# A change to a kernel

A Trainium2 kernel in Tile for eight cores. Each change is traced through the code before it is run; then its result is given, and at the end why.

## The inputs

From the reference program:

~~~python
D_MODEL = 1024
BATCH = 1
SEQ = 512
DEPTH = 2
HEAD_DIM = 64
N_SB_HEADS = 12
SB_WIDTH = N_SB_HEADS * HEAD_DIM
N_MEM_HEADS = 4
MEM_WIDTH = N_MEM_HEADS * HEAD_DIM
MEM_TOKENS = 256
MIX_WIDTH = SB_WIDTH + MEM_WIDTH
POOL_WINDOWS = (2, 4, 8, 16)
N_POOL_GROUPS = len(POOL_WINDOWS)
POOL_WIDTH = SB_WIDTH
POOL_GROUP = POOL_WIDTH // N_POOL_GROUPS
D_FF = -(-8 * D_MODEL // (3 * 256)) * 256
SB_BLOCK = 128
N_A_LAYERS = DEPTH // 2
N_B_LAYERS = DEPTH - N_A_LAYERS
EPS = 1e-6
kernel_name = "yoco_pool_stickbreak_hybrid"
_drawn_inputs = setup_float32
def setup_float32(seed: int = 0) -> dict:
    key = jax.random.key(0)
    ks = jax.random.split(key, 24)
    f32 = jnp.float32
    out_gain = (2.0 * DEPTH) ** -0.5
    def w(k, shape, fan_in, gain=1.0):
        return jax.random.normal(k, shape, f32) * (gain * fan_in ** -0.5)
    def g(k, shape):
        return 1.0 + 0.05 * jax.random.normal(k, shape, f32)
    na, nb = N_A_LAYERS, N_B_LAYERS
    return {
        "x": jax.random.normal(ks[0], (BATCH, SEQ, D_MODEL), f32),
        "mem": jax.random.normal(ks[1], (BATCH, MEM_TOKENS, D_MODEL), f32),
        "mem_norm": g(ks[2], (D_MODEL,)),
        "a_norm_mix": g(ks[3], (na, D_MODEL)),
        "a_w_in": w(ks[4], (na, D_MODEL, MIX_WIDTH), D_MODEL),
        "a_w_group": w(ks[5], (na, N_POOL_GROUPS, POOL_GROUP, POOL_GROUP), POOL_GROUP),
        "a_scale": g(ks[6], (na, POOL_WIDTH)),
        "a_w_mem_kv": w(ks[7], (na, D_MODEL, 2 * MEM_WIDTH), D_MODEL),
        "a_w_out": w(ks[8], (na, MIX_WIDTH, D_MODEL), MIX_WIDTH, out_gain),
        "a_norm_ffn": g(ks[9], (na, D_MODEL)),
        "a_w_gu": w(ks[10], (na, D_MODEL, 2 * D_FF), D_MODEL),
        "a_w_down": w(ks[11], (na, D_FF, D_MODEL), D_FF, out_gain),
        "kv_norm": g(ks[12], (D_MODEL,)),
        "w_kv": w(ks[13], (D_MODEL, 2 * SB_WIDTH), D_MODEL),
        "b_norm_mix": g(ks[14], (nb, D_MODEL)),
        "b_w_q": w(ks[15], (nb, D_MODEL, MIX_WIDTH), D_MODEL),
        "b_w_mem_kv": w(ks[16], (nb, D_MODEL, 2 * MEM_WIDTH), D_MODEL),
        "b_w_out": w(ks[17], (nb, MIX_WIDTH, D_MODEL), MIX_WIDTH, out_gain),
        "b_norm_ffn": g(ks[18], (nb, D_MODEL)),
        "b_w_gu": w(ks[19], (nb, D_MODEL, 2 * D_FF), D_MODEL),
        "b_w_down": w(ks[20], (nb, D_FF, D_MODEL), D_FF, out_gain),
        "final_norm": g(ks[21], (D_MODEL,)),
    }
def setup_float32(seed=0):
    import zlib
    import numpy as np
    out = dict(_drawn_inputs(seed))
    spreads = {}
    factors = {'mem_norm': 8.0,
     'a_norm_mix': 3.14,
     'a_scale': 2.838,
     'a_norm_ffn': 2.81,
     'kv_norm': 4.167,
     'b_norm_mix': 8.0,
     'b_norm_ffn': 3.206}
    for name, (base, spread) in spreads.items():
        noise = np.random.default_rng([zlib.crc32(name.encode()), seed]).standard_normal(out[name].shape)
        drawn = base * np.exp(spread * noise) if base else spread * noise
        out[name] = __import__('jax').numpy.asarray(drawn.astype(out[name].dtype))
    for name, factor in factors.items():
        out[name] = (out[name] * factor).astype(out[name].dtype)
    return out
def setup_inputs():
    return {k: jnp.asarray(v).astype(jnp.bfloat16) for k, v in setup_float32(0).items()}
~~~

## The kernel

This version passes the check below. Parts that the changes do not touch are left out, as marked.

~~~python
import numpy as np
import ml_dtypes
from concourse import mybir
import concourse.bass as bass
BF = mybir.dt.bfloat16
F32 = mybir.dt.float32
HF = mybir.dt.float16
ALU = mybir.AluOpType
ACT = mybir.ActivationFunctionType
AXL = mybir.AxisListType
ALL = [list(range(8))]
AX = ("core_a", "core_b", "hbm")
# ... lines 13 to 15 left out
def input_shard_spec():
    return {"a_w_down": (None, AX, None), "b_w_down": (None, AX, None)}
def _tables():
    bf = ml_dtypes.bfloat16
    common = np.zeros((128, 512), np.float32)
    i = np.arange(128)
    common[:, 0:128] = np.eye(128)
    common[:, 128:256] = -(i[:, None] > i[None, :]).astype(np.float32)
    common[:, 256:384] = -1.0
    common[:, 384:512] = 1.0
    band = np.zeros((8, 128, 400), np.float32)
    mask = np.zeros((8, 128, 16), np.float32)
    for c in range(8):
        g, half = c // 2, c % 2
        w = 2 ** (g + 1)
        t = np.arange(256)
        pos = t + 256 * half
        cnt = np.minimum(pos + 1, w)
        full = np.zeros((272, 256), np.float32)
        for tt in range(256):
            for d in range(w):
                src = tt - d
                if pos[tt] - d >= 0:
                    full[src + 16, tt] += 1.0 / cnt[tt]
            full[tt + 16, tt] -= 1.0
        band[c, :, 0:256] = full[16:144]
        band[c, :, 256:384] = full[144:272, 128:256]
        band[c, 0:16, 384:400] = full[0:16, 0:16]
        q = 16 * c + np.arange(16)
        mask[c] = np.where(i[:, None] < q[None, :], 0.0, NEG)
    return common.astype(bf), band.astype(bf), mask.astype(bf)
def kernel(tc, ins, outs):
    nc = tc.nc
    common_np, band_np, mask_np = _tables()
    common_d = nc.inline_tensor(common_np, name="tbl_common")
    band_d = nc.inline_tensor(band_np, name="tbl_band")
    mask_d = nc.inline_tensor(mask_np, name="tbl_mask")
    V, S, PE, G = nc.vector, nc.scalar, nc.tensor, nc.gpsimd
    def after(dma, inst):
        if inst is not None:
            tc.add_manual_dep(
                dma.ins,
                inst.ins.name,
                mybir.DependencyInfo(mybir.DependencyClass.Sync, mybir.DependencyReason.DATA),
                reason="hold a load back",
            )
    with (
        tc.sbuf_pool(name="wts", bufs=1) as wp,
        tc.sbuf_pool(name="act", bufs=1) as ap,
        tc.sbuf_pool(name="tmp", bufs=2) as tp,
        tc.psum_pool(name="pb", bufs=6) as pb,
        tc.psum_pool(name="psm", bufs=2) as psm,
    ):
        S.preload_act_table_set("natural_log_exp_and_others")
        pid = nc.sync.partition_id()
        grp = pid // 2
        half = pid % 2
        ld = nc.sync.dma_start
        com = wp.tile([128, 512], BF, name="com")
        ident, tri = com[:, 0:128], com[:, 128:256]
        nones, ones = com[:, 256:384], com[:, 384:512]
        vt = wp.tile([64, 128], BF, name="vt")
        V.memset(vt[:], 0.0)
        vecs = ["a_norm_ffn", "kv_norm", "b_norm_mix", "b_norm_ffn", "final_norm"]
        fgb = wp.tile([128, 16], BF, name="fgb")
        x = ins["x"][0]
        front = wp.tile([128, 8192], BF, name="front", tag="wq")
        xt = [front[:, 1024 * t : 1024 * t + 1024] for t in range(2)]
        mt = [front[:, 2048 + 1024 * t : 3072 + 1024 * t] for t in range(2)]
        wkvm = front[:, 4096:6144].rearrange("p (k a n) -> p k a n", k=8, a=4)
        halo = front[0:16, 6144:7168]
        xe = front[0:64, 7168:8192]
        front2 = wp.tile([128, 8192], BF, name="front2", tag="wo")
        win = front2[:, 0:2560].rearrange("p (k n) -> p k n", k=8)
        woa = front2[:, 2560:4608].rearrange("p (t n) -> p t n", t=2)
        wg = wp.tile([96, 2, 192], BF, name="wg")
        band = wp.tile([128, 400], BF, name="band")
        mask = wp.tile([128, 16], BF, name="mask")
        gu = {}
        wd = {}
# ... lines 96 to 128 stand in the diff
            src = ins[f"{nm}_w_gu"][0].rearrange("(k p) (t n) -> p k t n", p=128, t=2)
            for k in range(8):
                after(ld(out=gu[nm][:, k], in_=src[:, k, :, bass.ds(pid * 352, 352)]), dep if k < 4 else dep2)
            ds = ins[f"{nm}_w_down"][0]
# ... lines 133 to 138 stand in the diff
        V.memset(eps[:], EPS)
        fg = wp.tile([128, 16], F32, name="fg")
        V.tensor_copy(fg[:], fgb[:])
        bc = lambda a, shape: a.unsqueeze(len(a.shape)).to_broadcast(shape)
        stat = ap.tile([128, 5], F32, name="stat")
        rst = ap.tile([128, 5], F32, name="rst")
        xT = ap.tile([128, 8, 256], HF, name="xT", tag="drecv0")
        mT = ap.tile([128, 8, 256], HF, name="mT", tag="drecv1")
        hT = ap.tile([128, 8, 16], HF, name="hT")
        def rms_rows(src, rows, col):
            junk = tp.tile([128, 1024], BF, name="junk", bufs=1)
            S.activation(junk[0:rows], src, ACT.Square, accum_out=stat[0:rows, col : col + 1])
            S.activation(rst[0:rows, col : col + 1], stat[0:rows, col : col + 1], ACT.Ln, bias=eps[0:rows], scale=1.0 / 1024)
            S.activation(rst[0:rows, col : col + 1], rst[0:rows, col : col + 1], ACT.Exp, scale=-0.5)
        def flip(src, rows):
            ps = pb.tile([128, 8, rows], BF, name="big")
            sv = src.rearrange("p (j k) -> p k j", k=8)
            for k in range(8):
# ... lines 157 to 167 stand in the diff
            ps = pb.tile([rows, 256], F32, name="big")
            for k in range(8):
                PE.matmul(ps[:], src[:, k, :], win[:, k, 0:256], start=k == 0, stop=k == 7)
            ut = ap.tile([rows, 256], HF, name=f"u{t}")
# ... lines 172 to 199 stand in the diff
        pview = lambda a: a.rearrange("p (b s i) -> p s b i", b=2, s=8)
        def softmax_rows(ps, scale):
            mx = tp.tile([128, 1], F32, name="mx")
            nb = tp.tile([128, 1], F32, name="nb")
            sm = tp.tile([128, 1], F32, name="smx")
            rs = tp.tile([128, 1], F32, name="rsx")
            e = tp.tile([128, 256], F32, name="esm")
            pn = tp.tile([128, 256], HF, name="pn")
            V.tensor_reduce(mx[:], ps, axis=AXL.X, op=ALU.max)
            V.tensor_scalar(nb[:], mx[:], -scale, None, op0=ALU.mult)
            S.activation(e[:], ps, ACT.Exp, bias=nb[:], scale=scale, accum_out=sm[:])
            V.reciprocal(rs[:], sm[:])
# ... lines 212 to 218 stand in the diff
            for j in range(2):
                PE.transpose(pt[:, j, :], pn[:, 128 * j : 128 * j + 128], id16[:])
# ... lines 221 to 227 stand in the diff
        gains = wp.tile([128, 64], F32, name="gains")
        V.tensor_copy(gains[:], vps[:])
        gain = {n: gains[:, 8 * j : 8 * j + 8] for j, n in enumerate(vecs)}
        pT = ap.tile([96, 2, 256], HF, name="pooledT")
        for c in range(2):
            sl = slice(64 + 96 * c, 160 + 96 * c)
            ps = pb.tile([96, 256], F32, name="big")
            PE.matmul(ps[:], u[0][:, sl], band[:, 0:256], start=True, stop=False)
            PE.matmul(ps[:, 128:256], u[1][:, sl], band[:, 256:384], start=False, stop=False)
            PE.matmul(ps[:, 0:16], u[2][:, sl], band[0:16, 384:400], start=False, stop=True)
            V.tensor_copy(pT[:, c, :], ps[:])
        for t, (d0, dn) in enumerate(((0, 128), (128, 64))):
            ps = pb.tile([dn, 256], F32, name="big")
            for c in range(2):
                PE.matmul(ps[:], wg[:, c, d0 : d0 + dn], pT[:, c, :], start=c == 0, stop=c == 1)
            V.tensor_scalar(sview(slab[0:dn, t]), pview(ps[:]), gains[0:dn, 40 + t : 41 + t], None, op0=ALU.mult)
        xsend = ap.tile([128, 8, 8, 32], HF, name="xsend", tag="dsend0")
        pss = [pb.tile([128, 2, 256], F32, name="big") for _ in range(4)]
        for t in range(2):
            for m in range(8):
                PE.matmul(
                    pss[m // 2][:, m % 2, :], woa[:, t, 128 * m : 128 * m + 128], slab[:, t, :],
                    start=t == 0 and m % 2 == 0, stop=t == 1, skip_group_check=True,
                )
        for m in range(0, 8, 2):
            o = xsend[:, :, m : m + 2, :].rearrange("p s m t -> p m s t")
            i = pss[m // 2].rearrange("p m (s t) -> p m s t", s=8)
            if m % 4 == 0:
                S.activation(o, i, ACT.Copy)
            else:
                V.tensor_copy(o, i)
        xrecv = ap.tile([128, 8, 256], HF, name="xrecv")
        with tc.collective(replica_groups=ALL, shared_outs=[xrecv[:]], sems=1, stream="M") as cc:
            inc = cc.remote_dma_broadcast_einops(
# ... lines 262 to 293 stand in the diff
                inc = cc.remote_dma_broadcast_einops(
                    dst[:], h.rearrange("p k t -> p (k t)"), remote_sem=cc.sems[0], repeat="R p f -> S p R f"
# ... lines 296 to 305 stand in the diff
                    for k in range(8):
# ... lines 307 to 313 stand in the diff
                S.activation(e[0:sz], e[0:sz], ACT.Ln, bias=1.0)
                S.activation(e[0:sz], e[0:sz], ACT.Exp, scale=-1.0)
# ... lines 316 to 321 stand in the diff
                for mm_ in range(2):
                    for j, sz in enumerate(FT):
                        PE.matmul(
                            ps[:, mm_, :], wd[nm][0:sz, j, 128 * (m + mm_) : 128 * (m + mm_) + 128], actT[0:sz, j, :], start=j == 0, stop=j == 2
                        )
                o = dsend[:, :, m : m + 2, :].rearrange("p s m t -> p m s t")
                i = ps.rearrange("p m (s t) -> p m s t", s=8)
                if m % 4 == 0:
                    S.activation(o, i, ACT.Copy)
                else:
                    V.tensor_copy(o, i)
            drecv = ap.tile([128, 8, 256], HF, name=f"drecv{nm}{s}", tag=f"drecv{s}")
            with tc.collective(replica_groups=ALL, shared_outs=[drecv[:]], sems=1, stream=s) as cc:
                inc = cc.remote_dma_broadcast_einops(
# ... lines 336 to 380 stand in the diff
            V.memset(t_[:], 0.0)
            qbd.append(t_)
# ... lines 383 to 412 stand in the diff
            with tc.collective(replica_groups=ALL, shared_outs=[kall[s][:]], sems=1, stream=s) as cc:
                inc = cc.remote_dma_broadcast_einops(
                    kall[s][:], ks.rearrange("p i b m -> p (i b m)"), remote_sem=cc.sems[0], repeat="R p f -> S p R f"
                )
# ... lines 417 to 423 stand in the diff
            for m in range(6):
                PE.transpose(ps[:, 128 * m : 128 * m + 128], vT[:, m, :], id16[:])
            vs = ap.tile([32, 768], HF, name=f"vs{s}")
            V.tensor_copy(vs[:], ps[:])
            for b in range(2):
                vall[2 * s + b] = ap.tile([128, 768], HF, name=f"vall{2 * s + b}")
            with tc.collective(replica_groups=ALL, shared_outs=[vall[2 * s][:], vall[2 * s + 1][:]], sems=1, stream=s) as cc:
                inc = 0
                for b in range(2):
                    inc += cc.remote_dma_broadcast_einops(
                        vall[2 * s + b][:], vs[16 * b : 16 * b + 16, :], remote_sem=cc.sems[0], repeat="R p f -> S (R p) f"
                    )
# ... lines 436 to 449 stand in the diff
                    ps[64 * pr : 64 * pr + 64, :], qmb[s][:, pr].rearrange("p a b -> p (a b)"), kTB[:, pr, :], start=True, stop=True
                )
            pn = softmax_rows(ps[:], 0.125)
            pt = psm.tile([128, 2, 128], HF, name="sm")
            for j in range(2):
                PE.transpose(pt[:, j, :], pn[:, 128 * j : 128 * j + 128], id16[:])
            pmT = tp.tile([128, 2, 128], HF, name=f"pmT{s}")
            V.tensor_copy(pmT[:], pt[:])
            ps = psm.tile([128, 2, 64], F32, name="sm")
            for pr in range(2):
                for j in range(2):
                    PE.matmul(
                        ps[:, pr, :], vB[:, j, 2 * pr : 2 * pr + 2, :].rearrange("p a b -> p (a b)"), pmT[:, j, 64 * pr : 64 * pr + 64],
                        start=j == 0, stop=j == 1,
                    )
# ... lines 465 to 470 stand in the diff
                b0 = 1 if kb == nkb - 1 else 0
                nb = 2 - b0
# ... lines 473 to 484 stand in the diff
                    )
                zs.append(z)
                sp = tp.tile([128, 6, nb, 32], F32, name=f"sp{kb}", bufs=1)
                V.tensor_scalar(sp[:], z[:], 40.0, None, op0=ALU.min)
                S.activation(sp[:], sp[:], ACT.Exp)
                S.activation(sp[:], sp[:], ACT.Ln, bias=1.0)
                V.tensor_tensor(sp[:], sp[:], z[:], op=ALU.max)
                spb = tp.tile([128, 6, nb, 32], BF, name=f"spb{kb}", bufs=1)
                V.tensor_copy(spb[:], sp[:])
                sps.append(sp)
                spbs.append(spb)
            for kb in range(nkb):
                z = zs[kb]
                f2 = lambda a: a.rearrange("p a b c -> p (a b c)")
                PE.matmul(f2(z[:]), tri, f2(spbs[kb][:]), start=False, stop=True, skip_group_check=True)
                for k2 in range(kb + 1, nkb):
                    if k2 == nkb - 1:
                        PE.matmul(z[:, :, 1, :], nones, spbs[k2][:, :, 0, :], start=False, stop=True, skip_group_check=True)
                    else:
                        PE.matmul(f2(z[:]), nones, f2(spbs[k2][:]), start=False, stop=True, skip_group_check=True)
                V.tensor_tensor(sps[kb][:], z[:], sps[kb][:], op=ALU.subtract)
                w = tp.tile(list(z.shape), BF, name=f"w{kb}", bufs=1)
                S.activation(w[:], sps[kb][:], ACT.Exp)
                ws.append(w)
            ops = psm.tile([128, 6, 2, 32], F32, name="sm")
# ... lines 510 to 554 stand in the diff
~~~

## The check

Each version is built for the chip and then run in the instruction-level simulator with its race detector on. The run must end, and the outputs must be finite and agree with the reference within bounds. A version can fail by a data race, a semaphore race, a deadlock, NaN or inf, wrong values, a read of memory that it has not written, or a refusal by the build. The simulator fills memory that was never written with NaN and refuses most reads of bytes that still belong to an earlier tile. Tile gives a tile its slot at its first write; tiles of one tag take their slots in the order in which the code first writes them, while other ready work may be reordered; a deadlock over slots is found when the kernel is built.

## Change 1, to the kernel above

~~~diff
--- before.py
+++ after.py
@@ -96,33 +96,34 @@
         pk = lambda w: w.rearrange("(p k) n -> p k n", k=8)
         kp = lambda w: w.rearrange("(k p) n -> p k n", p=128)
         row = lambda nm: ins[nm] if len(ins[nm].shape) == 1 else ins[nm][0]
-        ld(out=xt[0], in_=x[bass.ds(half * 256, 128), :])
-        nc.scalar.dma_start(out=com[:], in_=common_d[:, :])
-        for n, nm in enumerate(("a_norm_mix", "mem_norm")):
-            nc.scalar.dma_start(out=fgb[:, 8 * n : 8 * n + 8], in_=row(nm).rearrange("(p k) -> p k", k=8))
-        ld(out=xt[1], in_=x[bass.ds(half * 256 + 128, 128), :])
-        ld(out=halo, in_=x[bass.ds(half * 240, 16), :])
-        ld(out=win[:, :, 64:320], in_=pk(ins["a_w_in"][0])[:, :, bass.ds(grp * 192, 256)])
-        ld(out=win[:, :, 0:64], in_=pk(ins["a_w_in"][0])[:, :, bass.ds(grp * 64 + 768, 64)])
-        for t in range(2):
-            nc.scalar.dma_start(out=mt[t], in_=ins["mem"][0, 128 * t : 128 * t + 128, :])
-        for nm, o in (("a", 0), ("b", 2)):
+        ld2 = nc.scalar.dma_start
+        for t in range(2):
+            ld(out=mt[t], in_=ins["mem"][0, 128 * t : 128 * t + 128, :])
+        ld2(out=com[:], in_=common_d[:, :])
+        for n, nm in enumerate(("mem_norm", "a_norm_mix")):
+            ld2(out=fgb[:, 8 * n : 8 * n + 8], in_=row(nm).rearrange("(p k) -> p k", k=8))
+        def load_mem_w(nm, o):
             src = pk(ins[f"{nm}_w_mem_kv"][0])
             for j in range(2):
                 ld(out=wkvm[:, :, o + j, :], in_=src[:, :, bass.ds(grp * 64 + 256 * j, 64)])
+        load_mem_w("a", 0)
+        for t in range(2):
+            ld(out=xt[t], in_=x[bass.ds(half * 256 + 128 * t, 128), :])
+        ld(out=halo, in_=x[bass.ds(half * 240, 16), :])
+        ld(out=win[:, :, 0:64], in_=pk(ins["a_w_in"][0])[:, :, bass.ds(grp * 64 + 768, 64)])
+        ld(out=win[:, :, 64:320], in_=pk(ins["a_w_in"][0])[:, :, bass.ds(grp * 192, 256)])
         ld(out=band[:], in_=band_d[bass.ds(pid, 1), :, :].rearrange("o p n -> (o p) n"))
         ld(out=wg[:], in_=ins["a_w_group"][0, bass.ds(grp, 1), :, :].rearrange("o (t p) n -> p (o t) n", p=96))
         ld(out=vt[40:41, :], in_=ins["a_scale"][:, bass.ds(grp * 192, 128)])
         ld(out=vt[41:42, 0:64], in_=ins["a_scale"][:, bass.ds(grp * 192 + 128, 64)])
+        for n, nm in enumerate(vecs):
+            ld(out=vt[8 * n : 8 * n + 8, :], in_=row(nm).rearrange("(k p) -> k p", p=128))
         wo_src = ins["a_w_out"][0]
         ld(out=woa[:, 0, :], in_=wo_src[bass.ds(grp * 192, 128), :])
         ld(out=woa[0:64, 1, :], in_=wo_src[bass.ds(grp * 192 + 128, 64), :])
         ld(out=woa[64:128, 1, :], in_=wo_src[bass.ds(grp * 64 + 768, 64), :])
         for kb in range(4):
             ld(out=xe[16 * kb : 16 * kb + 16, :], in_=x[bass.ds(pid * 16 + 128 * kb, 16), :])
-        for n, nm in enumerate(vecs):
-            ld(out=vt[8 * n : 8 * n + 8, :], in_=row(nm).rearrange("(k p) -> k p", p=128))
-        ld(out=mask[:], in_=mask_d[bass.ds(pid, 1), :, :].rearrange("o p n -> (o p) n"))
         def load_ffn(nm, dep=None, dep2=None):
             gu[nm] = wp.tile([128, 8, 2, 352], BF, name=f"gu{nm}")
             wd[nm] = wp.tile([128, 3, 1024], BF, name=f"wd{nm}")
@@ -133,6 +134,8 @@
             after(ld(out=wd[nm][:, 0:2, :], in_=ds[0:256, :].rearrange("(j p) n -> p j n", p=128)), dep2)
             after(ld(out=wd[nm][0:96, 2, :], in_=ds[256:352, :]), dep2)
         load_ffn("a")
+        load_mem_w("b", 2)
+        ld(out=mask[:], in_=mask_d[bass.ds(pid, 1), :, :].rearrange("o p n -> (o p) n"))
         id16 = wp.tile([128, 128], HF, name="id16")
         G.tensor_copy(id16[:], ident)
         eps = wp.tile([128, 1], F32, name="eps")
@@ -157,11 +160,31 @@
                 PE.transpose(ps[:, k, :], sv[:, k, :], ident[0:rows, 0:rows])
             return ps
         for t in range(2):
+            ps = flip(mt[t], 128)
+            V.tensor_tensor(mT[:, :, 128 * t : 128 * t + 128], ps[:], bc(fg[:, 0:8], [128, 8, 128]), op=ALU.mult)
+            rms_rows(mt[t], 128, 2 + t)
+        def mem_kv(dst, o, pool, nm):
+            for t in range(2):
+                ps = pool.tile([128, 128], F32, name=nm)
+                for k in range(8):
+                    PE.matmul(
+                        ps[:], mT[:, k, 128 * t : 128 * t + 128], wkvm[:, k, o : o + 2].rearrange("p a b -> p (a b)"),
+                        start=k == 0, stop=k == 7,
+                    )
+                S.activation(dst[:, t, :], ps[:], ACT.Copy, scale=rst[:, 2 + t : 3 + t])
+        kvs = ap.tile([128, 2, 128], HF, name="kvs")
+        mem_kv(kvs, 0, psm, "sm")
+        kTa = ap.tile([64, 256], HF, name="kTa")
+        ps = psm.tile([64, 256], HF, name="sm")
+        for t in range(2):
+            PE.transpose(ps[:, 128 * t : 128 * t + 128], kvs[:, t, 0:64], id16[:])
+        V.tensor_copy(kTa[:], ps[:])
+        for t in range(2):
             ps = flip(xt[t], 128)
-            V.tensor_tensor(xT[:, :, 128 * t : 128 * t + 128], ps[:], bc(fg[:, 0:8], [128, 8, 128]), op=ALU.mult)
+            V.tensor_tensor(xT[:, :, 128 * t : 128 * t + 128], ps[:], bc(fg[:, 8:16], [128, 8, 128]), op=ALU.mult)
             rms_rows(xt[t], 128, t)
         ps = flip(halo, 16)
-        V.tensor_tensor(hT[:], ps[:], bc(fg[:, 0:8], [128, 8, 16]), op=ALU.mult)
+        V.tensor_tensor(hT[:], ps[:], bc(fg[:, 8:16], [128, 8, 16]), op=ALU.mult)
         rms_rows(halo, 16, 4)
         u = []
         for t, (src, rows) in enumerate(((xT[:, :, 0:128], 128), (xT[:, :, 128:256], 128), (hT[:], 16))):
@@ -172,28 +195,11 @@
             col = t if t < 2 else 4
             S.activation(ut[:], ps[:], ACT.Copy, scale=rst[0:rows, col : col + 1])
             u.append(ut)
-        for t in range(2):
-            ps = flip(mt[t], 128)
-            V.tensor_tensor(mT[:, :, 128 * t : 128 * t + 128], ps[:], bc(fg[:, 8:16], [128, 8, 128]), op=ALU.mult)
-            rms_rows(mt[t], 128, 2 + t)
         qT = ap.tile([64, 256], HF, name="qT")
-        ps = psm.tile([64, 256], HF, name="sm")
-        for t in range(2):
-            PE.transpose(ps[:, 128 * t : 128 * t + 128], u[t][:, 0:64], id16[:])
-        V.tensor_copy(qT[:], ps[:])
-        kvs = ap.tile([128, 2, 2, 64], HF, name="kvs")
-        mkvb = ap.tile([128, 2, 128], HF, name="mkvb")
-        for t in range(2):
-            ps = psm.tile([128, 256], F32, name="sm")
-            for k in range(8):
-                PE.matmul(ps[:], mT[:, k, 128 * t : 128 * t + 128], wkvm[:, k].rearrange("p a b -> p (a b)"), start=k == 0, stop=k == 7)
-            S.activation(kvs[:, t].rearrange("p a b -> p (a b)"), ps[:, 0:128], ACT.Copy, scale=rst[:, 2 + t : 3 + t])
-            S.activation(mkvb[:, t, :], ps[:, 128:256], ACT.Copy, scale=rst[:, 2 + t : 3 + t])
-        kTa = ap.tile([64, 256], HF, name="kTa")
-        ps = psm.tile([64, 256], HF, name="sm")
-        for t in range(2):
-            PE.transpose(ps[:, 128 * t : 128 * t + 128], kvs[:, t, 0, :], id16[:])
-        V.tensor_copy(kTa[:], ps[:])
+        for t in range(2):
+            ps = psm.tile([64, 128], HF, name="sm")
+            PE.transpose(ps[:], u[t][:, 0:64], id16[:])
+            V.tensor_copy(qT[:, 128 * t : 128 * t + 128], ps[:])
         slab = ap.tile([128, 2, 256], HF, name="slab")
         prT = ap.tile([128, 2, 256], HF, name="prT")
         sview = lambda a: a.rearrange("p (s b i) -> p s b i", b=2, s=8)
@@ -212,7 +218,7 @@
             V.tensor_scalar(pn[:], e[:], rs[:], None, op0=ALU.mult)
             return pn
         for t in range(2):
-            ps = psm.tile([128, 256], F32, name="sm")
+            ps = pb.tile([128, 256], F32, name="big")
             PE.matmul(ps[:], qT[:, 128 * t : 128 * t + 128], kTa[:], start=True, stop=True)
             pn = softmax_rows(ps[:], 0.125)
             pt = psm.tile([128, 2, 128], HF, name="sm")
@@ -221,7 +227,7 @@
             V.tensor_copy(prT[:, :, 128 * t : 128 * t + 128], pt[:])
         ps = psm.tile([128, 256], F32, name="sm")
         for j in range(2):
-            PE.matmul(ps[64:128, :], kvs[:, j, 1, :], prT[:, j, :], start=j == 0, stop=j == 1)
+            PE.matmul(ps[64:128, :], kvs[:, j, 64:128], prT[:, j, :], start=j == 0, stop=j == 1)
         V.tensor_copy(sview(slab[64:128, 1]), pview(ps[64:128, :]))
         vps = psm.tile([128, 64], BF, name="sm")
         PE.transpose(vps[:], vt[:], ident[0:64, 0:64])
@@ -262,32 +268,40 @@
                 xrecv[:], xsend.rearrange("p s m t -> p s (m t)"), remote_sem=cc.sems[0], rearrange="R p S f -> S p R f"
             )
             cc.wait_inc(cc.sems[0], inc, acquire=[xrecv[:]])
-        mkv_all = ap.tile([128, 8, 256], HF, name="mkv_all")
-        with tc.collective(replica_groups=ALL, shared_outs=[mkv_all[:]], sems=1, stream="M") as cc:
-            inc = cc.remote_dma_broadcast_einops(
-                mkv_all[:], mkvb.rearrange("p a b -> p (a b)"), remote_sem=cc.sems[0], repeat="R p f -> S p R f"
-            )
-            cc.wait_inc(cc.sems[0], inc, acquire=[mkv_all[:]])
-        def norm(s, xT_, gs, tag, dt=HF):
+        def split(xn, nm):
+            hi = ap.tile([128, 256], BF, name=f"hi{nm}", tag=f"hi{nm[-1]}")
+            lo = ap.tile([128, 256], HF, name=f"lo{nm}", tag=f"lo{nm[-1]}")
+            xf = xn.rearrange("p a b -> p (a b)")
+            V.tensor_copy(hi[:], xf)
+            V.tensor_tensor(lo[:], xf, hi[:], op=ALU.subtract)
+            return hi, lo
+        def norm(s, ps_x, gs, nm, dt=HF, keep=True):
             sq = tp.tile([128, 8, 32], BF, name="sq")
-            S.activation(sq[:], xT_[:], ACT.Square)
+            S.activation(sq[:], ps_x[:], ACT.Square)
             ps = psm.tile([128, 32], F32, name="sm")
             for k in range(8):
                 PE.matmul(ps[:], ones, sq[:, k, :], start=k == 0, stop=k == 7)
             r = tp.tile([128, 32], F32, name=f"r{s}")
             S.activation(r[:], ps[:], ACT.Ln, bias=eps[:], scale=1.0 / 1024)
             S.activation(r[:], r[:], ACT.Exp, scale=-0.5)
-            res = []
+            xgs = []
             for j, g in enumerate(gs):
                 xg = tp.tile([128, 8, 32], F32, name=f"xg{j}")
-                V.tensor_tensor(xg[:], xT_[:], bc(gain[g], [128, 8, 32]), op=ALU.mult)
-                h = tp.tile([128, 8, 32], dt, name=f"h{s}{j}{tag}", tag=f"h{s}{j}")
+                V.tensor_tensor(xg[:], ps_x[:], bc(gain[g], [128, 8, 32]), op=ALU.mult)
+                xgs.append(xg)
+            if keep:
+                xn = tp.tile([128, 8, 32], F32, name="xn")
+                V.tensor_copy(xn[:], ps_x[:])
+            res = []
+            for j, xg in enumerate(xgs):
+                h = tp.tile([128, 8, 32], dt, name=f"h{s}{j}{nm}", tag=f"h{s}{j}")
                 V.tensor_tensor(h[:], xg[:], r.unsqueeze(1).to_broadcast([128, 8, 32]), op=ALU.mult)
                 res.append(h)
-            return res
-        def proj(ps_out, w, kslice, rhs_of_k, nk=8):
-            for k in range(nk):
-                PE.matmul(ps_out, w[:, k, kslice], rhs_of_k(k), start=k == 0, stop=k == nk - 1)
+            return res, split(xn, f"{nm}{s}") if keep else None
+        def proj(ps_out, w, kslice, rhs_of_k, first):
+            for k in range(8):
+                mm = PE.matmul(ps_out, w[:, k, kslice], rhs_of_k(k), start=first and k == 0, stop=k == 7, skip_group_check=True)
+            return mm
         def gather_h(s, h, nm):
             dst = ap.tile([128, 8, 256], HF, name=f"hall{nm}{s}", tag=f"hall{s}")
             with tc.collective(replica_groups=ALL, shared_outs=[dst[:]], sems=1, stream=s) as cc:
@@ -296,10 +310,9 @@
                 )
                 cc.wait_inc(cc.sems[0], inc, acquire=[dst[:]])
             return dst
-        def ffn(s, nm, hall):
+        def ffn_up(s, nm, hall, marks):
             actT = ap.tile([128, 3, 256], HF, name=f"actT{nm}{s}", tag=f"actT{s}")
             hv = hall.rearrange("p r (k t) -> p r k t", k=8)
-            marks = []
             for j, sz in enumerate(FT):
                 ps = pb.tile([128, 2, 256], F32, name="big")
                 for t in range(2):
@@ -307,7 +320,7 @@
                         mm = PE.matmul(
                             ps[0:sz, t, :], gu[nm][:, k, t, 128 * j : 128 * j + sz], hv[:, :, k, :], start=k == 0, stop=k == 7
                         )
-                marks.append(mm)
+                marks[f"gu{nm}{s}{j}"] = mm
                 e = tp.tile([128, 256], F32, name="e")
                 V.tensor_scalar(e[0:sz], ps[0:sz, 0, :], -40.0, None, op0=ALU.max)
                 S.activation(e[0:sz], e[0:sz], ACT.Exp, scale=-1.0)
@@ -316,6 +329,8 @@
                 e1 = tp.tile([128, 256], F32, name="e1")
                 V.tensor_tensor(e1[0:sz], e[0:sz], ps[0:sz, 0, :], op=ALU.mult)
                 V.tensor_tensor(actT[0:sz, j, :], e1[0:sz], ps[0:sz, 1, :], op=ALU.mult)
+            return actT
+        def ffn_down(s, nm, actT):
             dsend = ap.tile([128, 8, 8, 32], HF, name=f"dsend{nm}{s}", tag=f"dsend{s}")
             for m in range(0, 8, 2):
                 ps = pb.tile([128, 2, 256], F32, name="big")
@@ -336,45 +351,33 @@
                     drecv[:], dsend.rearrange("p s m t -> p s (m t)"), remote_sem=cc.sems[0], rearrange="R p S f -> S p R f"
                 )
                 cc.wait_inc(cc.sems[0], inc, acquire=[drecv[:]])
-            return drecv, marks
-        def fold(s, drecv, xprev, nm):
+            return drecv
+        def flat(t):
+            return t.rearrange("p a b -> p (a b)")
+        def fold(s, parts, res):
             ps = psm.tile([128, 8, 32], F32, name="sm")
-            for r in range(8):
-                PE.matmul(ps.rearrange("p a b -> p (a b)"), ident, drecv[:, r, :], start=r == 0, stop=r == 7)
-            xn = ap.tile([128, 8, 32], F32, name=f"x{nm}{s}")
-            V.tensor_tensor(xn[:], ps[:], xprev, op=ALU.add)
-            return xn
-        x1, hallA = [], []
-        for s in range(2):
+            terms = [res[0][:], res[1][:]] + parts
+            for n, t in enumerate(terms):
+                mm = PE.matmul(flat(ps), id16[:] if t.dtype == HF else ident, t, start=n == 0, stop=n == len(terms) - 1)
+            return ps, mm
+        marks, xres, hall, drecv = {}, {}, {}, {}
+        def stage_a(s):
             ps = psm.tile([128, 8, 32], F32, name="sm")
             for n in range(4):
-                PE.matmul(
-                    ps.rearrange("p a b -> p (a b)"), ident, xrecv[:, 2 * n + s, :], start=n == 0, stop=False, skip_group_check=True
-                )
+                PE.matmul(flat(ps), id16[:], xrecv[:, 2 * n + s, :], start=n == 0, stop=False, skip_group_check=True)
             own = slice(32 * s, 32 * s + 32)
             for k in range(8):
-                PE.matmul(
+                mm = PE.matmul(
                     ps[:, k, :], xe[own, 128 * k : 128 * k + 128], ident[own, own], start=False, stop=k == 7, skip_group_check=True
                 )
-            xn = ap.tile([128, 8, 32], F32, name=f"x1{s}")
-            V.tensor_copy(xn[:], ps[:])
-            x1.append(xn)
-            (h,) = norm(s, xn, ["a_norm_ffn"], "A")
-            hallA.append(gather_h(s, h, "A"))
-        kTB = ap.tile([128, 2, 256], HF, name="kTB")
-        mv = mkv_all.rearrange("p (g h) (t c) -> p g h t c", h=2, t=2)
-        for pr in range(2):
-            for t in range(2):
-                kk = tp.tile([128, 2, 64], HF, name="kk")
-                V.tensor_copy(kk[:], mv[:, 2 * pr : 2 * pr + 2, 0, t, 0:64])
-                ps = psm.tile([128, 128], HF, name="sm")
-                PE.transpose(ps[:], kk.rearrange("p a b -> p (a b)"), id16[:])
-                V.tensor_copy(kTB[:, pr, 128 * t : 128 * t + 128], ps[:])
-        vB = ap.tile([128, 2, 4, 64], HF, name="vB")
-        for t in range(2):
-            V.tensor_copy(vB[:, t], mv[:, :, 0, t, 64:128])
-        mexp = ap.tile([128, 6, 2, 16], BF, name="mexp")
-        V.tensor_copy(mexp.rearrange("p a b c -> p (a b) c"), mask.unsqueeze(1).to_broadcast([128, 12, 16]))
+            marks[f"x1{s}"] = mm
+            (h,), xres[s] = norm(s, ps, ["a_norm_ffn"], "A")
+            hall[s] = gather_h(s, h, "A")
+        stage_a(0)
+        stage_a(1)
+        wkv = wp.tile([128, 8, 1536], BF, name="wkv")
+        wq = wp.tile([128, 8, 1024], BF, name="wq", tag="wq")
+        wob = wp.tile([128, 8, 1024], BF, name="wob", tag="wo")
         qbd, qmb = [], []
         for s in range(2):
             t_ = ap.tile([128, 6, 2, 2, 16], HF, name=f"qbd{s}")
@@ -383,30 +386,18 @@
             t_ = ap.tile([128, 2, 2, 32], HF, name=f"qmb{s}")
             V.memset(t_[:], 0.0)
             qmb.append(t_)
-        kall, vall = {}, {}
-        wkv = wp.tile([128, 8, 1536], BF, name="wkv")
-        wq = wp.tile([128, 8, 1024], BF, name="wq", tag="wq")
-        wob = wp.tile([128, 8, 1024], BF, name="wob", tag="wo")
-        dA, marks = [], []
-        for s in range(2):
-            d, mk = ffn(s, "a", hallA[s])
-            dA.append(d)
-            marks += mk
-        for k in range(0, 8, 2):
-            after(ld(out=wkv[:, k : k + 2, :], in_=kp(ins["w_kv"])[:, k : k + 2, :]), marks[0])
-        for k in range(0, 8, 4):
-            after(ld(out=wq[:, k : k + 4, :], in_=kp(ins["b_w_q"][0])[:, k : k + 4, :]), marks[1])
-        for k in range(0, 8, 4):
-            after(ld(out=wob[:, k : k + 4, :], in_=kp(ins["b_w_out"][0])[:, k : k + 4, :]), marks[3])
-        load_ffn("b", marks[4], marks[4])
-        hallB, x2, x3, dB = [], [], [], []
-        for s in range(2):
-            xn = fold(s, dA[s], x1[s][:], "2")
-            x2.append(xn)
-            hk, hq = norm(s, xn, ["kv_norm", "b_norm_mix"], "B")
+        def stage_b(s):
+            actT = ffn_up(s, "a", hall[s], marks)
+            drecv[s] = ffn_down(s, "a", actT)
+        kall, vall, oBs = {}, {}, {}
+        def stage_c(s, hook=None):
+            ps, marks[f"x2{s}"] = fold(s, [drecv[s][:, r, :] for r in range(8)], xres[s])
+            if hook:
+                hook()
+            (hk, hq), xres[s] = norm(s, ps, ["kv_norm", "b_norm_mix"], "B")
             ps = psm.tile([128, 6, 32], F32, name="sm")
             for m in range(6):
-                proj(ps[:, m, :], wkv, slice(128 * m, 128 * m + 128), lambda k: hk[:, k, :])
+                proj(ps[:, m, :], wkv, slice(128 * m, 128 * m + 128), lambda k: hk[:, k, :], True)
             ks = ap.tile([128, 16, 2, 6], HF, name=f"ks{s}")
             S.activation(ks.rearrange("p i b m -> p m b i"), ps.rearrange("p m (b i) -> p m b i", b=2), ACT.Copy)
             kall[s] = ap.tile([128, 8, 192], HF, name=f"kall{s}")
@@ -417,7 +408,7 @@
                 cc.wait_inc(cc.sems[0], inc, acquire=[kall[s][:]])
             ps = psm.tile([128, 6, 32], F32, name="sm")
             for m in range(6):
-                proj(ps[:, m, :], wkv, slice(768 + 128 * m, 896 + 128 * m), lambda k: hk[:, k, :])
+                proj(ps[:, m, :], wkv, slice(768 + 128 * m, 896 + 128 * m), lambda k: hk[:, k, :], True)
             vT = tp.tile([128, 6, 32], HF, name=f"vT{s}")
             S.activation(vT[:], ps[:], ACT.Copy)
             ps = psm.tile([32, 768], HF, name="sm")
@@ -436,14 +427,15 @@
                 cc.wait_inc(cc.sems[0], inc, acquire=[vall[2 * s][:], vall[2 * s + 1][:]])
             ps = psm.tile([128, 8, 32], F32, name="sm")
             for m in range(8):
-                proj(ps[:, m, :], wq, slice(128 * m, 128 * m + 128), lambda k: hq[:, k, :])
+                mm = proj(ps[:, m, :], wq, slice(128 * m, 128 * m + 128), lambda k: hq[:, k, :], True)
+            marks[f"q{s}"] = mm
             for h in range(2):
                 pp = slice(64 * h, 64 * h + 64)
                 V.tensor_scalar(
                     qbd[s][pp, :, :, h, :], ps[pp, 0:6, :].rearrange("p m (b i) -> p m b i", b=2), 0.125, None, op0=ALU.mult
                 )
                 V.tensor_copy(qmb[s][pp, :, h, :], ps[pp, 6:8, :])
-            oB = ap.tile([128, 8, 32], HF, name=f"oB{s}")
+            oBs[s] = oB = ap.tile([128, 8, 32], HF, name=f"oB{s}")
             ps = psm.tile([128, 256], F32, name="sm")
             for pr in range(2):
                 PE.matmul(
@@ -465,6 +457,8 @@
             for h in range(2):
                 pp = slice(64 * h, 64 * h + 64)
                 V.tensor_copy(oB[pp, 6:8, :], ps[pp, :, 32 * h : 32 * h + 32])
+        def stage_d(s):
+            oB = oBs[s]
             nkb = 2 * s + 2
             zs, sps, spbs, ws = [], [], [], []
             for kb in range(nkb):
@@ -473,12 +467,13 @@
                 z = pb.tile([128, 6, nb, 32], F32, name="big")
                 kv4 = kall[kb // 2].rearrange("p r (i b m) -> p (r i) b m", m=6, b=2)
                 for pr in range(6):
-                    PE.matmul(
+                    mm = PE.matmul(
                         z[:, pr].rearrange("p a b -> p (a b)"),
                         kv4[:, :, kb % 2, pr],
                         qbd[s][:, pr, b0:2].rearrange("p a b c -> p (a b c)"),
                         start=pr == 0, stop=True, skip_group_check=True,
                     )
+                marks[f"z{s}{kb}"] = mm
                 if kb >= 2 * s:
                     PE.matmul(
                         z[:, :, 0, :], ident, mexp.rearrange("p a b c -> p a (b c)"), start=False, stop=True, skip_group_check=True
@@ -510,45 +505,88 @@
             for pr in range(6):
                 for kb in range(nkb):
                     b0 = 1 if kb == nkb - 1 else 0
-                    PE.matmul(
+                    mm = PE.matmul(
                         ops[:, pr, b0:2, :].rearrange("p a b -> p (a b)"),
                         vall[kb][:, 128 * pr : 128 * pr + 128],
                         ws[kb][:, pr].rearrange("p a b -> p (a b)"),
                         start=kb == 0, stop=kb == nkb - 1, skip_group_check=True,
                     )
+            marks[f"pv{s}"] = mm
             for h in range(2):
                 pp = slice(64 * h, 64 * h + 64)
                 V.tensor_copy(
                     oB[pp, 0:6, :].rearrange("p m (b i) -> p m b i", b=2), ops[pp, :, :, 16 * h : 16 * h + 16]
                 )
+        def stage_e(s):
             ps = psm.tile([128, 8, 32], F32, name="sm")
+            for n, t in enumerate(xres[s]):
+                PE.matmul(flat(ps), id16[:] if t.dtype == HF else ident, t[:], start=n == 0, stop=False, skip_group_check=True)
             for m in range(8):
-                proj(ps[:, m, :], wob, slice(128 * m, 128 * m + 128), lambda k: oB[:, k, :])
-            xn = ap.tile([128, 8, 32], F32, name=f"x3{s}")
-            V.tensor_tensor(xn[:], ps[:], x2[s][:], op=ALU.add)
-            x3.append(xn)
-            (h,) = norm(s, xn, ["b_norm_ffn"], "C")
-            hallB.append(gather_h(s, h, "B"))
-        for s in range(2):
-            d, _ = ffn(s, "b", hallB[s])
-            dB.append(d)
-        for s in range(2):
-            xn = fold(s, dB[s], x3[s][:], "4")
-            (y,) = norm(s, xn, ["final_norm"], "D", BF)
+                proj(ps[:, m, :], wob, slice(128 * m, 128 * m + 128), lambda k: oBs[s][:, k, :], False)
+            (h,), xres[s] = norm(s, ps, ["b_norm_ffn"], "C")
+            hall[s] = gather_h(s, h, "B")
+        def stage_f(s):
+            actT = ffn_up(s, "b", hall[s], marks)
+            drecv[s] = ffn_down(s, "b", actT)
+        def stage_g(s):
+            ps, _ = fold(s, [drecv[s][:, r, :] for r in range(8)], xres[s])
+            (y,), _ = norm(s, ps, ["final_norm"], "D", BF, False)
             ps = psm.tile([32, 1024], BF, name="sm")
             for k in range(8):
                 PE.transpose(ps[:, 128 * k : 128 * k + 128], y[:, k, :], ident)
             yo = ap.tile([32, 1024], BF, name=f"yo{s}")
             V.tensor_copy(yo[:], ps[:])
-            ya2 = ap.tile([128, 2, 1024], BF, name=f"ya{s}", tag=f"hall{s}")
-            ya = [ya2[:, b, :] for b in range(2)]
-            with tc.collective(replica_groups=ALL, shared_outs=[ya2[:]], sems=1, stream=s) as cc:
+            ya = ap.tile([128, 2, 1024], BF, name=f"ya{s}", tag=f"hall{s}")
+            with tc.collective(replica_groups=ALL, shared_outs=[ya[:]], sems=1, stream=s) as cc:
                 inc = 0
                 for b in range(2):
                     inc += cc.remote_dma_broadcast_einops(
-                        ya[b], yo[16 * b : 16 * b + 16, :], remote_sem=cc.sems[0], repeat="R p f -> S (R p) f"
-                    )
-                cc.wait_inc(cc.sems[0], inc, acquire=[ya2[:]])
+                        ya[:, b, :], yo[16 * b : 16 * b + 16, :], remote_sem=cc.sems[0], repeat="R p f -> S (R p) f"
+                    )
+                cc.wait_inc(cc.sems[0], inc, acquire=[ya[:]])
             for b in range(2):
                 kb = 2 * s + b
-                ld(out=outs[0][0, 128 * kb : 128 * kb + 128, :], in_=ya[b])
+                ld(out=outs[0][0, 128 * kb : 128 * kb + 128, :], in_=ya[:, b, :])
+        stage_b(0)
+        mkvb = ap.tile([128, 2, 128], HF, name="mkvb")
+        mem_kv(mkvb, 2, psm, "sm")
+        mkv_all = ap.tile([128, 8, 256], HF, name="mkv_all")
+        with tc.collective(replica_groups=ALL, shared_outs=[mkv_all[:]], sems=1, stream="M") as cc:
+            inc = cc.remote_dma_broadcast_einops(
+                mkv_all[:], mkvb.rearrange("p a b -> p (a b)"), remote_sem=cc.sems[0], repeat="R p f -> S p R f"
+            )
+            cc.wait_inc(cc.sems[0], inc, acquire=[mkv_all[:]])
+        kTB = ap.tile([128, 2, 256], HF, name="kTB")
+        mv = mkv_all.rearrange("p (g h) (t c) -> p g h t c", h=2, t=2)
+        for pr in range(2):
+            for t in range(2):
+                kk = tp.tile([128, 2, 64], HF, name="kk")
+                V.tensor_copy(kk[:], mv[:, 2 * pr : 2 * pr + 2, 0, t, 0:64])
+                ps = psm.tile([128, 128], HF, name="sm")
+                PE.transpose(ps[:], kk.rearrange("p a b -> p (a b)"), id16[:])
+                V.tensor_copy(kTB[:, pr, 128 * t : 128 * t + 128], ps[:])
+        vB = ap.tile([128, 2, 4, 64], HF, name="vB")
+        for t in range(2):
+            V.tensor_copy(vB[:, t], mv[:, :, 0, t, 64:128])
+        mexp = ap.tile([128, 6, 2, 16], BF, name="mexp")
+        V.tensor_copy(mexp.rearrange("p a b c -> p (a b) c"), mask.unsqueeze(1).to_broadcast([128, 12, 16]))
+        for k in range(0, 8, 2):
+            after(ld(out=wkv[:, k : k + 2, :], in_=kp(ins["w_kv"])[:, k : k + 2, :]), marks["gua00"])
+        up1 = ffn_up(1, "a", hall[1], marks)
+        def load_wq(k, mark):
+            after(ld(out=wq[:, k : k + 4, :], in_=kp(ins["b_w_q"][0])[:, k : k + 4, :]), marks[mark])
+        load_wq(0, "gua11")
+        stage_c(0, lambda: load_wq(4, "x20"))
+        drecv[1] = ffn_down(1, "a", up1)
+        stage_c(1)
+        stage_d(0)
+        for k in range(0, 8, 2):
+            after(ld(out=wob[:, k : k + 2, :], in_=kp(ins["b_w_out"][0])[:, k : k + 2, :]), marks["z00" if k < 4 else "z01"])
+        stage_e(0)
+        stage_d(1)
+        load_ffn("b", marks["pv0"], marks["z13"])
+        stage_e(1)
+        stage_f(0)
+        stage_f(1)
+        stage_g(0)
+        stage_g(1)
~~~

### Trace

1. Hunks in order.
 - Loads: `mt`, `com`, and `fgb` (now `mem_norm` then `a_norm_mix`) come first. `load_mem_w` splits the `wkvm` loads, half "b" and `mask` moving behind `load_ffn("a")`.
 - Memory front: flip of `mt`, `mem_kv`, `kvs` as `[128, 2, 128]`, and `kTa` move ahead of x. `fg` halves swap.
 - `qT` uses two `[64, 128]` tiles. The softmax scores move from `sm` to `big`.
 - `split` adds tags `hi0/hi1/lo0/lo1`. `norm` reads PSUM. `proj` gains `first`.
 - `ffn` becomes `ffn_up` and `ffn_down`, with `marks` a dict.
 - `fold` adds the residual on PE. The stages become functions a to g, called in a new order; `wq` and `wob` loads get new marks.

2. Gain columns. Loop n=0 writes `fgb[:, 0:8]` from `mem_norm`; n=1 writes `8:16` from `a_norm_mix`. `mT` multiplies by `fg[:, 0:8]`, `xT` and `hT` by `fg[:, 8:16]`. All three agree with the swapped list.

3. `wkvm` is `[128, 8, 4, 64]` inside `front`. `load_mem_w("a", 0)` fills a=0,1 (K at column offset 0, V at 256); "b" fills a=2,3. `mem_kv(kvs, 0, ...)` reads `o : o + 2`, 128 columns with K first. The readers `kvs[:, t, 0:64]` and `kvs[:, j, 64:128]` match. `mem_kv(mkvb, 2, ...)` gives the same layout, and `mv[..., 0:64]` and `64:128` read it as before. The scale `rst[:, 2 + t : 3 + t]` is written by `rms_rows(mt[t], 128, 2 + t)` earlier. `id16` and `eps` are also set before this block.

4. Does `front` lose its bytes too early to `wq`, which has the same tag? `wq` is created before `stage_b(0)`, but its slot comes at its first write, `load_wq(0, "gua11")`. Accessors of `front` before that line: xt, halo, mt, `xe` in `stage_a(0)` and `stage_a(1)`, and wkvm in `mem_kv(mkvb, 2, ...)`, called right after `stage_b(0)`. None follows. Tile's release covers every accessor, so the write waits. `wob` against `front2` is easier: win and woa are consumed before stage a.

5. `mT` holds tag `drecv1` and is now read late. Its next tenant is `drecva1`, first written in `drecv[1] = ffn_down(1, "a", up1)`, after `mem_kv(mkvb...)`. `xT` in `drecv0` is read last by the u matmuls, before `stage_b(0)`. Later, `drecvb0` follows `fold` of `drecva0` in `stage_c(0)`. No reader is stranded behind a new tenant.

6. `hi`/`lo` tags: in `norm`, `split(xn, f"{nm}{s}")` gives "A0", whose `nm[-1]` is "0". So hi0 carries A0, B0, C0 with one buffer. Is A0 overwritten before use? `stage_c(0)` runs `fold` on `xres[0]` (A0) first, then norm writes B0; `stage_e(0)` reads B0 into PSUM, then writes C0; `stage_g(0)` reads C0 and has keep False. `lo` behaves alike. Each new write depends only on earlier accesses, so no slot cycle.

7. `norm` from PSUM. `ps_x` takes one of two `sm` slots, the sum of squares the other. Everything that frees `ps_x` (Square, the `xg` products, the `xn` copy) precedes the `r` multiplication and needs no third `sm`. The next `sm` therefore becomes free. ScalarE's Square and VectorE's `xg` read one bank; the Trainium skill's PSUM page says even two reads collide, but Tile orders same-bank accesses of two engines. Each VectorE op has one PSUM input: `ps_x` beside an SBUF gain. With keep False, the conditional binds only to the second tuple member, so `xn` is never touched.

8. PE sums. In `fold`, n=0 starts over all 256 fp32 columns (1 KiB, one bank) and the last of ten terms stops. HF terms take `id16`, BF `hi` takes `ident`. In `stage_e`, `hi` starts over the whole tile, `lo` adds, then `proj(..., False)` gives start False for m=0 through m=7, so all 64 matmuls add to the residual. In `stage_c`, `proj(..., True)` starts at each m's k=0; that clears the bank's bits, but earlier m are complete and their data remain. Stage a starts once and then adds xe with start False. The sums are right.

9. Precision: `hi` is bf16 of x, `lo` the fp16 remainder, together about 19 bits. The identity products are exact into fp32. Received HF values now meet `id16`. Nothing here departs by a visible amount.

10. Mark names. `ffn_up` writes `gua00`..`gua02` in `stage_b(0)`, then `gua10`..`gua12` in `up1`. `gua00` is used after the former and `gua11` after the latter. `x20` is set in `stage_c(0)` before `hook()`. `z00` and `z01` come from `stage_d(0)` (nkb=2), `pv0` from its end, `z13` from `stage_d(1)` (nkb=4, kb=3). Every lookup follows its assignment, and `mm` is bound in each.

11. Can the sync queue block itself? Its order is wkv (gua00), wq first half (gua11), wq second half (x20), wob (z00, z01), `load_ffn("b")` (pv0, z13), outputs. gua11 needs hall[1] and gua, loaded early. x20 needs `drecv[0]` and A0. z00 needs kall[0] (wkv) and qbd[0] (both wq halves), all earlier. pv0 and z13 need kall and vall of both s, not wob. `stage_e` needs wob, already issued; `stage_f` needs the b weights. No load waits on a later one.

12. Stage data. `stage_d(0)` uses kall[0], vall[0] and vall[1], from `stage_c(0)`. `stage_d(1)` uses kb 0..3, so kall[0], kall[1] and four vall, after `stage_c(1)`. `oBs[s]` gets rows m=6:8 in stage c and 0:6 in stage d, before stage e. `kTB`, `vB` and `mexp` are written before `stage_c(0)`, and `mask` loads ahead of them. The qbd and qmb memsets precede the stages.

13. PSUM `big`: `stage_d(1)` holds four z tiles of six slots; `stage_d(0)` holds two, freed by its own subtracts. `ffn_up(1)` drains its three before `ffn_down(1)`, with `stage_c(0)` between using only `sm`. The softmax scores in `big` are `[128, 256]` fp32, 1 KiB. The two `qT` tiles cycle through `sm` and fill columns 0:128 and 128:256.

14. Collectives: stream 0 runs hallA, drecva, kall, vall, hallB, drecvb, ya; stream 1 the same; stream M runs xrecv, then mkv_all. Each has its own wait with `acquire`. All cores run the same program, and the new interleaving crosses only streams. `ya[:, b, :]` names the same bytes as the old `ya[b]`; hallB's reader, `ffn_up` "b", precedes it in tag `hall{s}`.

15. Space: six to eight fp32 residual tiles of 1 KiB go; hi, lo and two `xn` buffers add about 4 KiB. The total falls.

16. Weighing: no step ends in a failure. The riskiest new access is the late `mem_kv(mkvb, 2, psm, "sm")`, reading `front` and `mT` while their tags wait for `wq` and `drecva1`; it is closed by its place ahead of `load_wq(0, "gua11")` and `ffn_down(1, "a", up1)`. Second is the two-slot `sm` pool under `norm`, closed by the `xn` copy coming before the next tile. The remaining doubt lies in builder checks on mixed-type accumulation and in the omitted lines. The forecast is a pass.

Verdict before the run: it passes the check (chance of passing: 85 in 100).

### Result

The version passed the check.

## Why change 1 passed

A near version read memory that it had not written, or went out of bounds:

~~~text
concourse.bass_interp.WorkerFailure: Worker process crashed during simulation: 1 (exit code 1), 3 (exit code 1), 4 (exit code 1), 5 (exit code 1), 6 (exit code 1), 7 (exit code 1), 8 (exit code 1)
Worker 1 raised RuntimeError: Attempt to read data for sbuf tensor wq_492 (id: 70) accessed memory that's potentially conflicting with
- front_116 (line 82, id: 9)
(The other workers' errors are in this exception's `raised`, and on stderr.)
~~~

From that version to this one:

~~~diff
--- before.py
+++ after.py
@@ -391,6 +391,8 @@
             drecv[s] = ffn_down(s, "a", actT)
         kall, vall, oBs = {}, {}, {}
-        def stage_c(s):
+        def stage_c(s, hook=None):
             ps, marks[f"x2{s}"] = fold(s, [drecv[s][:, r, :] for r in range(8)], xres[s])
+            if hook:
+                hook()
             (hk, hq), xres[s] = norm(s, ps, ["kv_norm", "b_norm_mix"], "B")
             ps = psm.tile([128, 6, 32], F32, name="sm")
@@ -571,8 +573,10 @@
         for k in range(0, 8, 2):
             after(ld(out=wkv[:, k : k + 2, :], in_=kp(ins["w_kv"])[:, k : k + 2, :]), marks["gua00"])
-        stage_c(0)
-        stage_b(1)
-        for k in range(0, 8, 4):
-            after(ld(out=wq[:, k : k + 4, :], in_=kp(ins["b_w_q"][0])[:, k : k + 4, :]), marks["gua11" if k == 0 else "x20"])
+        up1 = ffn_up(1, "a", hall[1], marks)
+        def load_wq(k, mark):
+            after(ld(out=wq[:, k : k + 4, :], in_=kp(ins["b_w_q"][0])[:, k : k + 4, :]), marks[mark])
+        load_wq(0, "gua11")
+        stage_c(0, lambda: load_wq(4, "x20"))
+        drecv[1] = ffn_down(1, "a", up1)
         stage_c(1)
         stage_d(0)
~~~

The easiest place to break was `wq`, which shares tag `"wq"` with `front`. In `stage_c(0)` the queries come from `proj(ps[:, m, :], wq, ...)`, which reads all eight k slices. Those reads must follow the writes of `wq` in code order.

This version meets that: `load_wq(0, "gua11")` writes slices 0 to 3 before the call, and the hook writes 4 to 7 after `fold` has set `marks["x20"]` and before the projection. `up1 = ffn_up(1, ...)` is moved ahead so that `gua11` exists by then.

In the near version `stage_c(0)` ran first and both `wq` loads followed it, after `stage_b(1)`. The projection therefore read a tile with no earlier write. The message names the pair, `wq_492` against `front_116`: the bytes still belonged to `front`. The deciding rule, refusal of an earlier tile's bytes, comes from the stated check and this message, not a skill page.

Once a write comes first, it waits for the last users of `front`, `xe` in `stage_a` and `wkvm` in `mem_kv(mkvb, 2, ...)`, both earlier in the code.

On a chip. No chip run of this version is shown, and a pass in the simulator leaves that open.

The trace in hindsight. Steps 4, 10 and 11 came nearest to it: slot at first write, `x20` set before `hook()`, and both `wq` halves ahead of `z00`. No step tested outright that `wq` is written before the query `proj` inside `stage_c(0)`; step 12 lists that stage's data without `wq`, so the near version's fault was only touched.

Step 11 is false in "pv0 and z13 need kall and vall of both s". `pv0` needs `vall[0]` and `vall[1]`, both from s=0; `z13` reads `kall[1]` and no `vall`. Its conclusion stands. Step 12 is too broad in "The qbd and qmb memsets precede the stages": the calls `stage_a(0)` and `stage_a(1)` come before them in the code. They do precede `stage_c(0)`, the first call that uses those tiles, so nothing follows from it.

The pass settles step 16's doubt about builder checks on mixed fp16 and bf16 terms, and finds no fault from the left-out lines.

To carry over. When a weight load is moved past or into a function that reads its tile, and the tile shares a tag with an earlier one, check that every slice read has its load earlier in code order, and that the load's own dependency mark already exists there.
